# A change to a kernel

A Trainium2 kernel in raw Bass. Each change is traced through the code before it is run; then its result is given, and at the end why.

## The inputs

From the reference program:

~~~python
D_MODEL = 2048
BATCH = 1
SEQ = 256
DEPTH = 1
HEAD_DIM = 64
N_HEADS_SWA = 16
N_KV_SWA = 2
N_HEADS_FOX = 16
WINDOW = 128
BLOCK = 128
D_FF = 5632
CONV_WIDTH = 3
EPS = 1e-6
D_SWA = N_HEADS_SWA * HEAD_DIM
D_KV_SWA = N_KV_SWA * HEAD_DIM
D_FOX = N_HEADS_FOX * HEAD_DIM
D_MIX = D_SWA + D_FOX
D_IN = D_SWA + 2 * D_KV_SWA + 3 * D_FOX + N_HEADS_FOX
HEAD_DIM_2 = 128
DIL_PATTERNS = ((128, 1), (512, 4), (2048, 16))
A_HEADS_PER_GROUP = 4
A_HEADS = A_HEADS_PER_GROUP * len(DIL_PATTERNS)
A_OUT = A_HEADS_PER_GROUP * HEAD_DIM_2
B_HEADS = 8
B_WIDTH = B_HEADS * HEAD_DIM_2
MOBA_BLOCK = 256
MOBA_TOPK = 3
MOBA_CHUNK = 32
N_HEADS_TOTAL = A_HEADS + B_HEADS
N_BUCKETS = 32
MAX_DISTANCE = 2048
D_FF_2 = 4 * D_MODEL
SCALE = HEAD_DIM_2 ** -0.5
A_QKV = 3 * A_HEADS * HEAD_DIM_2
B_QKV = 3 * B_WIDTH
IN_WIDTH = A_QKV + B_QKV + 2 * D_MODEL
_drawn_inputs = setup_inputs
def setup_inputs(seed=0):
    out = dict(first_inputs(seed))
    for name, value in second_inputs(seed + 1).items():
        if name != "x":
            out[name + "_2"] = value
    return out
def setup_inputs(seed=0):
    import zlib
    import numpy as np
    out = dict(_drawn_inputs(seed))
    spreads = {}
    factors = {'conv_b': 3.313,
     'g_mix_2': 8.0,
     'q_norm_a_2': 8.0,
     'k_norm_a_2': 8.0,
     'q_norm_b_2': 8.0,
     'k_norm_b_2': 8.0,
     'g_mlp_2': 4.324}
    for name, (base, spread) in spreads.items():
        noise = np.random.default_rng([zlib.crc32(name.encode()), seed]).standard_normal(out[name].shape)
        drawn = base * np.exp(spread * noise) if base else spread * noise
        out[name] = __import__('jax').numpy.asarray(drawn.astype(out[name].dtype))
    for name, factor in factors.items():
        out[name] = (out[name] * factor).astype(out[name].dtype)
    return out
~~~

## The kernel

This version passes the check below. Parts that the changes do not touch are left out, as marked.

~~~python
from contextlib import ExitStack
import numpy as np
import concourse.bass as bass
from concourse import mybir
F32 = mybir.dt.float32
F32R = mybir.dt.float32r
ALU = mybir.AluOpType
ACT = mybir.ActivationFunctionType
AX = mybir.AxisListType
P = 128
T = 256
D = 2048
KT = D // P
# ... lines 14 to 16 left out
HD1 = 64
N_SWA = 16
N_KV = 2
N_FOX = 16
# ... lines 21 to 25 left out
A_HEADS = 12
A_SLOTS = 4
GROUPS = ((128, 1), (512, 4), (2048, 16))
B_HEADS = 8
N_BUCKETS = 32
MAX_DISTANCE = 2048
# ... lines 32 to 37 stand in the diff
AHEAD = 3
TOKENS = ("dn1_0", "dn1_1", "dn1_2", "dn2_0", "dn2_1", "dn2_2", "dn2_3")
TURNS = (7, 9, 11, 13)
WIDE = {"up1_0": 4, "up2_0": 3}
TOGETHER = 11
MIX_PARTS = (0, 16, 32, 36, 44)
# ... lines 44 to 47 left out
PARTS = 4
GROUPS_IN2 = 3 * A_SLOTS * HEADS_IT // PARTS
KG = 4
KPG = KT // KG
POINTS = 8
# ... lines 53 to 55 left out
    at = 0
# ... lines 57 to 77 left out
        at = POINTS * (g + 1) + late
# ... lines 79 to 82 left out
        it, s = divmod(h, HEADS_IT)
# ... lines 84 to 107 left out
CS = {}
# ... lines 109 to 115 left out
class Stage:
    def __init__(self, name, iters, units, blocks, mtiles, prev):
        self.name, self.iters, self.units, self.blocks, self.mtiles = name, iters, units, blocks, mtiles
        assert sum(mtiles) == (units * blocks if name != "mix2" else sum(4 * n for _, _, n in MIX_UNITS)) and blocks <= UNIT
        self.start = [sum(mtiles[:p]) for p in range(len(mtiles))]
        self.nm = len(mtiles)
# ... lines 122 to 124 left out
        self.prev = prev
        if prev:
            prev.next = self
        self.next = None
# ... lines 129 to 139 stand in the diff
    def t(self, it, p):
        return self.g(it, p) - self.copied - (3 * self.nm if self.name == TOKENS[-1] else 0)
# ... lines 142 to 153 left out
    def splits(self, p):
        until = self.start[p] // self.blocks + AHEAD if p < self.nm - 1 else self.units - 1 + AHEAD
        before = self.start[p - 1] // self.blocks + AHEAD if p else AHEAD - 1
        return range(before + 1, until + 1)
def make_stages():
# ... lines 159 to 165 stand in the diff
        add(f"up1_{c}", n // 2, 4, 16, [16] * 4)
# ... lines 167 to 176 left out
        self.eng, self.sem, self.per, self.base, self.n = eng, sem, per, index * per, 0
# ... lines 178 to 183 left out
def build(nc, dram, out):
    stages = make_stages()
    ST = {s.name: s for s in stages}
# ... lines 187 to 192 left out
    with ctx:
        def sb(name, shape, dt=F32):
            return ctx.enter_context(nc.sbuf_tensor(name, shape, dt))
        def sem(name):
            return ctx.enter_context(nc.semaphore(name))
        raw = sb("raw", [P, RAW_SLOTS, UNIT * P // 2])
        whi = sb("whi", [P, W_SLOTS, UNIT * P], F32R)
        wlo = sb("wlo", [P, W_SLOTS, UNIT * P], F32R)
        x = sb("x", [P, KT, T])
        y = sb("y", [P, KT, T])
        hS = sb("hS", [P, KT, 2 * T], F32R)
# ... lines 204 to 206 left out
        tab = sb("tab", [P, A_HEADS + B_HEADS + N_DIST])
        heads = sb("heads", [P, 5 * 2 * T])
        vN = sb("vN", [P, 5, 2, P])
        vT = sb("vT", [P, T])
        tmp = sb("tmp", [P, 2, T])
        bias5 = sb("bias5", [P, 5, T])
        sq = sb("sq", [P, 2 * T])
        sq2 = sb("sq2", [P, T])
# ... lines 215 to 217 left out
        og = sb("og", [P, 2, T])
        ms = sb("ms", [P, 8])
        rs = sb("rs", [P, 8])
# ... lines 221 to 225 left out
        nm = sb("nm", [P, 5, 2])
# ... lines 227 to 246 left out
        def in2_normed(h):
            return (sq[:, :], tmp[:, :, :].rearrange("p a t -> p (a t)"))[h % 2]
        def by_tokens(st, it):
# ... lines 250 to 255 stand in the diff
            w = tensor[:, slot, 0:n * 4 * P].rearrange("p (k m n) -> p k m n", k=n, m=4)
# ... lines 257 to 277 left out
        q_swa, q_fox, k_fox, k_swa = (hb(i) for i in range(4))
# ... lines 279 to 288 left out
        ident = cs[:, CS["ident"]:CS["ident"] + P]
        ones = cs[:, CS["ones"]:CS["ones"] + P]
        triu = cs[:, CS["triu"]:CS["triu"] + P]
        def cst(name, n=1):
            return cs[:, CS[name]:CS[name] + n]
        def par(name, k=0, n=1):
            o = PV[name]
            if isinstance(k, int):
                return pv[:, o + k:o + k + n]
            return pv[:, bass.ds(k + o, n)]
        G = [ctx.enter_context(nc.psum_tensor(f"G{i}", [P, 512], F32)) for i in range(2)]
        SB = [ctx.enter_context(nc.psum_tensor(f"SB{i}", [P, 512], F32)) for i in range(5)]
        MB = ctx.enter_context(nc.psum_tensor("MB", [P, 512], F32))
        landed = [sem(f"landed{i}") for i in range(RAW_SLOTS)]
        landed8 = [sem(f"landed_in2_{i}") for i in range(8)]
        hi_done, lo_done = sem("hi_done"), sem("lo_done")
        unit_used = sem("unit_used")
        mt_done = sem("mt_done")
        tmp_done = sem("tmp_done")
        summed = sem("summed")
        ev_done = sem("ev_done")
        gains_in, const_in, masks_in = sem("gains_in"), sem("const_in"), sem("masks_in")
# ... lines 311 to 313 left out
        rows_in_sb, rows_out, rows_ps = sem("rows_in_sb"), sem("rows_out"), sem("rows_ps")
        bias_used = sem("bias_used")
        h_ready, h_hi = sem("h_ready"), sem("h_hi")
        a_ready, a_hi = sem("a_ready"), sem("a_hi")
        half_set = sem("half_set")
        nsq, nfold, nsum, nms, npow, nbc, ncopy = (
            sem(f"norm_{n}") for n in ("sq", "fold", "sum", "ms", "pow", "spread", "copied"))
        s_mm, s_nm, s_exp, s_rden, s_norm = (sem(f"att1_{n}") for n in ("scores", "maxima", "exps", "recips", "probs"))
# ... lines 322 to 329 stand in the diff
        scores2 = sem("att2_scores")
        copied2_third = sem("att2_third_copied")
        hn_sq, hn_mm, hn_ms, hn_pow, hn_done, hn_k = (
            sem(f"head_norm_{n}") for n in ("sq", "turned", "ms", "pow", "done", "keys"))
        y_step, sqy, sqa, yg = sem("y_step"), sem("y_squared"), sem("squares_added"), sem("y_gained")
        u_scaled, conv_step, gelu_done, u_used, u_done = (
            sem(f"hidden_{n}") for n in ("scaled", "conv", "gelu", "product", "copied"))
# ... lines 337 to 347 left out
        NORM_IN = {"pre": 0, "up1_0": 4, "in2": 6, "up2_0": 7}
        GAIN = {0: "pre_mix", 1: "pre_ffn", 4: "g_mlp2"}
        FILL = {"pre": 0, "up1_0": 1, "out2": 3, "up2_0": 4}
        H_FROM = {"pre": 0, "up1_0": KT, "in2": 2 * KT, "out2": 4 * KT, "up2_0": 5 * KT}
        H_BASE = {f: H_FROM[name] for name, f in FILL.items()}
        NORM_AT = {n: i + 1 for i, n in enumerate((0, 1, 2, 3, 4, 6, 7))}
# ... lines 354 to 363 left out
            return tensor[:, bass.ds(i, 1), :].rearrange("p a t -> p (a t)")
# ... lines 365 to 375 stand in the diff
        def input_of(st, p):
            on_a = st.name == "out1" or st.name[:3] in ("dn1", "up2")
            return aS if on_a else hS
# ... lines 379 to 386 stand in the diff
                return (G[st.bank(0)], SB[2], SB[3], G[st.bank(1)])[p]
# ... lines 388 to 403 left out
        COPIED = {n: i + 1 for i, n in enumerate((0, 1, 2, 4, 7))}
# ... lines 405 to 421 left out
        def fold(eng, n, first, last):
            for i in range(first, last):
                if i:
                    eng.wait_ge(nfold, FOLD_BASE[n] + i)
                if i < 3:
                    eng.wait_ge(nsq, 4 * (n // 2 - 1 if n else 0) + i + 2)
                    dst, src = y[:, 0:4, :], y[:, 4 * i + 4:4 * i + 8, :]
                else:
                    h = 2 if i == 3 else 1
                    dst, src = y[:, 0:h, :], y[:, h:2 * h, :]
                eng.tensor_tensor(dst, dst, src, ALU.add).then_inc(nfold, 1)
        STEPS = {
            "in1": [("L3", 2, 2), ("S1", 0, 1), ("T0", 0, 1), ("E1", 0, 1), ("V", 1, 1), ("D1", 1, 1), ("O0", 1, 1),
                    ("R0", 1, 0), ("S0", 2, 0), ("T1", 2, 1), ("E0", 2, 0), ("D0", 3, 0),
# ... lines 436 to 442 stand in the diff
            STEPS[_n] = [("X0", 1, 0), ("X1", 2, 0), ("F0", 2, 0), ("X2", 3, 0), ("F1", 3, 0), ("G0", 3, 0),
# ... lines 444 to 465 left out
        def run_stage(eng, st, step, mtile, carry=True):
# ... lines 467 to 503 left out
        def _(sp):
            def load(st, it, k, halves=(0, 1)):
                for half in halves:
                    h = st.piece(it, k, half)
                    slot = st.landing(it, k, half) % RAW_SLOTS
                    a, b = (0, st.half) if half == 0 else (st.half, st.blocks)
                    if not (isinstance(it, int) and h < RAW_SLOTS):
                        sp.wait_ge(lo_done, h - (RAW_SLOTS - 1))
                    src = dram[st.name]
                    if st.name == "mix2":
                        r, c, n = MIX_UNITS[k]
                        rows = src.rearrange("(m r) p c -> m r p c", r=4)[it * 4 + 2 * half:it * 4 + 2 * half + 2, r]
                        sp.dma_start(raw[:, slot, 0:2 * n * P].rearrange("p (m c) -> p m c", m=2),
                                     rows[:, :, c * P:(c + n) * P].rearrange("m p c -> p m c")).then_inc(landed[slot], 16)
                        continue
                    if by_tokens(st, it if isinstance(it, int) else 0):
                        rows = src[bass.ds(it * 4 + 2 * half, 2)][:, :, 4 * k * P:4 * (k + 1) * P]
                        sp.dma_start(raw[:, slot, 0:(b - a) * P].rearrange("p (r c) -> p r c", r=2),
                                     rows.rearrange("r p c -> p r c")).then_inc(landed[slot], 16)
                        continue
# ... lines 524 to 529 stand in the diff
                for part in range(PARTS):
# ... lines 531 to 542 left out
            def load_x(j):
                sp.dma_start(x[:, 4 * j:4 * j + 4, :], xT_d[:, 4 * j:4 * j + 4, :]).then_inc(x_in[j], 16)
            m0 = CS["causal"]
# ... lines 546 to 557 stand in the diff
                    sp.wait_ge(rows_in_sb, 1)
                    sp.dma_start(bias_rows, bias5[0:A_HEADS + B_HEADS, :, :].rearrange(
# ... lines 560 to 566 stand in the diff
                                if turn:
                                    sp.wait_ge(bias_used, 5 * (turn - 1) + 3)
# ... lines 569 to 604 left out
        def w0(v):
            return not isinstance(v, int) or v > 0
        @block.tensor
        def _(pe):
            def mm(o, w, m, start, stop, half_first=False):
                return pe.matmul(o, w, m, start=start, stop=stop, skip_group_check=half_first)
# ... lines 611 to 802 left out
# ... lines 803 to 810 stand in the diff
                    pe.wait_ge(sig_done, 2 * ST["mix2"].iters)
# ... lines 812 to 826 left out
            def blocks(st, it, p, a, b):
# ... lines 828 to 834 left out
                def hooks_and_waits(kk):
                    if st.name == "out2" and first and (p, kk) == (0, 5):
                        pe.wait_ge(mix_c, ST["mix2"].iters + 2)
                        turn_mixed(ST["mix2"].iters - 1, (1,)).then_inc(mix_turned, 1)
                    if st.prev and st.prev.name == TOKENS[-2] and first and (p, kk) in ((1, 4), (2, 4)):
# ... lines 840 to 847 stand in the diff
                        norm_sums(NORM_IN[st.name])
# ... lines 849 to 857 left out
                def weights(kk):
                    k, within = divmod(st.start[p] + kk, st.blocks)
                    slot = (st.ubase + k) % W_SLOTS
# ... lines 861 to 867 stand in the diff
                def residue(kk):
                    return mm(acc_bank[:, T:], weights(kk)[2][1], X[:, first_block + kk, 0:T], kk == 0 and turned,
# ... lines 870 to 913 left out
            def in2_stage(st):
# ... lines 915 to 935 left out
                for h in range(1, GROUPS_IN2):
                    g = st.g(0, h)
                    for kk in range(KT):
# ... lines 939 to 952 left out
                        for half in range(2):
# ... lines 954 to 959 left out
                            if half == 0 and kk % KPG == 0:
                                one.then_inc(unit_used, 1)
                    end.then_inc(mt_done, 1)
            def norm_sums(n):
# ... lines 964 to 969 stand in the diff
                split_sum = n in (3, 7)
                for c in range(2):
                    total = (yT[:, c, 0:P] if n == 6 else
                             y[:, 0, c * P:(c + 1) * P] if src == "x" else acc[:, src, c * P:(c + 1) * P])
                    end = mm(SB[4 * c][:, 0:1], total, ones[:, 0:1], True, not split_sum)
                    if c == 0 and n == 3:
                        end.then_inc(unit_used, 1)
                if split_sum:
                    if n in FILL_IN:
                        idle_work(FILL_IN[n][0])
                    pe.wait_ge(sqy, KT if n == 3 else 2 * KT)
                    for c in range(2):
                        end = mm(SB[4 * c][:, 0:1], sq2[:, c * P:(c + 1) * P], ones[:, 0:1], False, True)
                end.then_inc(nsum, 1)
                if n in FILL_IN:
                    idle_work(FILL_IN[n][1])
# ... lines 986 to 996 left out
            def scores(b, it):
                q = 2 * it + b
                pe.wait_ge(ev_done, ST["in1"].g(it, 0 if b == 0 else 2) + 1)
                if w0(q - 1):
                    pe.wait_ge(t_copy, q - 1)
                qt, kt = (q_swa, k_swa) if b == 0 else (q_fox, k_fox)
                for par_ in range(2):
                    at = slice(64 * par_, 64 * par_ + 64)
                    bank = SB[2 * b + par_]
                    for o, qs, nk in ((bank[:, 0:P], slice(0, P), P), (bank[:, P:P + T], slice(P, T), T)):
                        end = mm(o, qt[at, qs], kt[at, 0:nk], True, True)
                end.then_inc(s_mm, 1)
# ... lines 1009 to 1012 left out
            def step(name, it):
                if name[:4] == "sums":
                    norm_sums(int(name[4]))
# ... lines 1016 to 1038 stand in the diff
                    pe.wait_ge(v_copy, it + 1)
# ... lines 1040 to 1092 left out
                elif name[0] == "O":
# ... lines 1094 to 1098 left out
                    for s in ss:
# ... lines 1100 to 1105 stand in the diff
            for st in stages:
# ... lines 1107 to 1117 stand in the diff
                    mix_stage(st)
# ... lines 1119 to 1121 left out
        def _(act):
            def split(st, it, k, halves=range(PARTS)):
# ... lines 1124 to 1200 left out
            def mtile(st, it, p, last):
# ... lines 1202 to 1219 left out
                if apart(st, p, last):
                    act.wait_ge(low_mm, APART.index(st.name) + 1)
                    act.wait_ge(ev_done, g - 1)
                    act.activation(tmp[:, st.bank(p), :], MB[:, 0:T], ACT.Copy).then_inc(tmp_done, 1)
                    if st.next and st.next.name in NORM_BEFORE:
# ... lines 1225 to 1242 stand in the diff
                        end = act.activation(probs[s][:, cols], probs[s][:, cols], ACT.Exp, bias=nm[:, m, n:n + 1],
# ... lines 1244 to 1250 left out
            def step(name, it):
# ... lines 1252 to 1277 left out
                elif name[0] == "F":
                    if ST_NOW[1][:3] == "up2":
                        p = int(name[1])
                        i = KT * int(ST_NOW[1][4]) + it * 4 + p
                        act.wait_ge(r_done, i + 1)
# ... lines 1283 to 1293 stand in the diff
                    q = 2 * it + b
# ... lines 1295 to 1356 left out
                elif name[0] == "O":
                    b, ss = GROUP[name[1]]
                    act.wait_ge(outputs2, 3 * it + b + 1)
                    act.activation(tile_of(aS, it if b == 0 else A_SLOTS + 2 * it + b - 1)[:, 0:T], MB[:, 0:T],
                                   ACT.Copy).then_inc(a_hi, 1)
            def spread(n):
# ... lines 1363 to 1368 stand in the diff
                        wait_x(act, n, t)
                        act.activation(hS[:, t, 0:T], x[:, t, :], ACT.Copy, scale=par(GAIN[f], t)).then_inc(h_hi, 1)
                def squares(j):
                    act.activation(y[:, 4 * j:4 * j + 4, :], x[:, 4 * j:4 * j + 4, :], ACT.Square).then_inc(nsq, 1)
                if f == 0:
# ... lines 1374 to 1387 stand in the diff
                        squares(j)
# ... lines 1389 to 1422 left out
            for st in stages:
                if st.name in NORM_BEFORE:
                    split(st, 0, AHEAD, range(1, PARTS))
                if st.name in ("pre", "up1_0"):
# ... lines 1427 to 1437 stand in the diff
                    mix_stage(st)
# ... lines 1439 to 1441 left out
        def _(dve):
            def split(st, it, k, halves=range(PARTS)):
                slot = st.slot(it, k)
                if st.name == "in2":
                    h_w, l_w = (w[:, slot, :].rearrange("p (k c n) -> p k c n", k=KPG, c=PARTS) for w in (whi, wlo))
                    for part in halves:
                        j = st.piece(it, k, part) - st.pbase
                        dve.wait_ge(hi_done, st.piece(it, k, part) + 1)
                        dve.tensor_tensor(l_w[:, :, part, :], raw8[:, IN2_SLOT(j), :].rearrange("p (k n) -> p k n", k=KPG),
                                          h_w[:, :, part, :].bitcast(F32), ALU.subtract).then_inc(lo_done, 1)
                    return
                for half in [h for h in halves if h < 2]:
                    h0 = st.landing(it, k, half)
                    a, b = (0, st.half) if half == 0 else (st.half, st.blocks)
                    dve.wait_ge(hi_done, st.piece(it, k, half) + 1)
                    if by_tokens(st, it):
                        dve.tensor_tensor(group_weights(wlo, slot, half, depth(st, k)), group_raw(h0 % RAW_SLOTS, depth(st, k)),
                                          group_weights(whi, slot, half, depth(st, k)).bitcast(F32), ALU.subtract).then_inc(lo_done, 1)
                        continue
                    dve.tensor_tensor(wlo[:, slot, a * P:b * P], raw[:, h0 % RAW_SLOTS, 0:(b - a) * P],
                                      whi[:, slot, a * P:b * P].bitcast(F32), ALU.subtract).then_inc(lo_done, 1)
# ... lines 1463 to 1504 left out
                def lows(half, j):
                    for t in range(4 * j, 4 * j + 4):
                        dve.wait_ge(h_hi, H_FROM["in2"] + KT * half + t + 1)
                        dve.scalar_tensor_tensor(hS[:, t, T + half * P:T + (half + 1) * P], x[:, t, half * P:(half + 1) * P],
                                                 par("g_mix2", t), hS[:, t, half * P:(half + 1) * P].bitcast(F32),
                                                 ALU.mult, ALU.subtract).then_inc(h_ready, 1)
# ... lines 1511 to 1603 left out
            def read_out(st, it, p):
                g = st.g(it, p)
                A = accumulator(st, it, p)[:, 0:T]
                B = tmp[:, st.bank(p), :]
                dve.wait_ge(tmp_done, st.t(it, p) + 1)
                def add_to(dest):
                    dve.tensor_tensor(dest, A, B, ALU.add).then_inc(ev_done, 1)
# ... lines 1611 to 1616 stand in the diff
                    dve.tensor_tensor(dest, A, B, ALU.add).then_inc(summed, 1)
                    times_rms(dest)
# ... lines 1619 to 1640 stand in the diff
                    else:
# ... lines 1642 to 1677 left out
            def step(name, it):
# ... lines 1679 to 1684 left out
                elif name[0] == "H":
                    m = it * 4 + int(name[1])
# ... lines 1687 to 1695 stand in the diff
# ... lines 1696 to 1843 left out
            def norm(n):
                _, width = NORMS[n]
                dve.wait_ge(nsum, NORM_AT[n])
                for c in range(2):
                    end = dve.tensor_scalar(ms[:, c:c + 1], SB[4 * c][:, 0:1], 1.0 / width, EPS, ALU.mult, ALU.add)
                end.then_inc(nms, 1)
# ... lines 1850 to 1853 left out
            def fill_x(f, n):
                if n:
# ... lines 1856 to 1867 left out
                    for t in range(done, KT):
# ... lines 1869 to 1879 stand in the diff
# ... lines 1880 to 1918 left out
                for pair in range(2):
                    t = MIX_KEPT + 2 * pair
                    dve.wait_ge(h_hi, H_FROM["out2"] + t + 2)
                    dve.tensor_tensor(hS[:, t:t + 2, T:], (SB[0], SB[4])[pair][:, :].rearrange("p (m t) -> p m t", m=2),
                                      hS[:, t:t + 2, 0:T].bitcast(F32), ALU.subtract).then_inc(h_ready, 2)
                look_ahead(st, st.iters - 1, st.units - 1)
            dve.wait_ge(gains_in, 16)
# ... lines 1926 to 1931 stand in the diff
            for st in stages:
# ... lines 1933 to 1941 left out
                if st.name in ("pre", "up1_0"):
# ... lines 1943 to 1952 stand in the diff
# ... lines 1953 to 1973 left out
# ... lines 1974 to 1979 stand in the diff
                pool.wait_ge(nms, NORM_AT[n])
                pool.tensor_tensor(rs[:, 0:2], ms[:, 0:2], nhalf[:, 0:2], ALU.pow).then_inc(npow, 1)
            def step(name, it):
                st = ST_NOW[3]
                if name[0] == "Y":
                    before = {"out1": 0, "out2": 1}[st]
# ... lines 1986 to 2023 left out
            def forget_bands(iters):
# ... lines 2025 to 2027 left out
                for it in range(iters):
                    if it:
                        pool.wait_ge(pos_done, 2 * it)
# ... lines 2031 to 2036 stand in the diff
# ... lines 2037 to 2070 left out
    for half in range(2):
# ... lines 2072 to 2116 left out
    rows = np.concatenate([swa_tile(j) for j in range(8)] + [np.arange(o_k, D)])
    wo = w_out[rows]
    d["out1"] = as_units([cols(wo, m) for m in range(KT)], 16)
    at = 0
# ... lines 2121 to 2150 left out
    tab = np.zeros((P, A_HEADS + B_HEADS + N_DIST), np.float32)
# ... lines 2152 to 2162 left out
    dram = {n: nc.dram_tensor(f"in_{n}", v.shape, F32, kind="ExternalInput").ap() for n, v in arrays.items()}
# ... lines 2164 to 2167 left out
~~~

## The check

Each version is built for the chip and then run in the instruction-level simulator with its race detector on. The run must end, and the outputs must be finite and agree with the reference within bounds. A version can fail by a data race, a semaphore race, a deadlock, NaN or inf, wrong values, a read of memory that it has not written, or a refusal by the build. The simulator fills memory that was never written with NaN and refuses most reads of bytes that still belong to an earlier tile.

## Change 1, to the kernel above

~~~diff
--- before.py
+++ after.py
@@ -32,6 +32,8 @@
 FF2 = 4 * D
 F2T = FF2 // P
 N_DIST = 384
+PRE_COLS = 2 * N_KV * HD1 + N_FOX
+PRE_RUN = 2
 RAW_SLOTS = 4
 W_SLOTS = 4
 UNIT = 16
@@ -129,11 +131,11 @@
         self.bank0 = (prev.bank0 + prev.nm * (1 if prev.nm % 2 and prev.iters == 1 else 0)) % 2 if prev else 0
         self.half = (blocks + 1) // 2
         self.pieces = PARTS if name == "in2" else 2
-        self.copied = (prev.copied + (prev.iters * prev.nm if prev.name in TOKENS + ("mix2",) else 0)) if prev else 0
+        self.copied = (prev.copied + (prev.iters * prev.nm if prev.name in TOKENS + ("mix2", "pre") else 0)) if prev else 0
         self.pbase = prev.pbase + prev.iters * prev.units * prev.pieces if prev else 0
         self.rbase = prev.rbase + (0 if prev.name == "in2" else 2 * prev.iters * prev.units) if prev else 0
         self.wide = name in ("up1_0", "up2_0")
-        self.scaled = {"pre": 3, "in1": 4}.get(name, 4 if name[:3] == "up2" else 0)
+        self.scaled = {"in1": 4}.get(name, 4 if name[:3] == "up2" else 0)
         self.sbase = prev.sbase + prev.iters * prev.scaled if prev else 0
     def g(self, it, p):
         return it * self.nm + (self.gbase + p)
@@ -159,7 +161,7 @@
     out = []
     def add(*a):
         out.append(Stage(*a, out[-1] if out else None))
-    add("pre", 1, 3, 16, [16] * 3)
+    add("pre", 1, 4, 16, [16] * 4)
     add("in1", 8, 4, 16, [16] * 4)
     add("out1", 4, 4, 16, [8, 8] * 4)
     for c, n in enumerate(CHUNKS1):
@@ -250,6 +252,21 @@
             return st.name == "mix2" or st.name in TOKENS and (st.name != TOKENS[-1] or it < 3)
         def token_banks(it):
             return (SB[2], SB[3]) if it % 2 == 0 else (SB[0], SB[4])
+        def pre_banks():
+            return SB[2], SB[3]
+        def pre_weights(tensor, j):
+            at = j % 2 * PRE_RUN * PRE_COLS
+            return tensor[:, j // 2, at:at + PRE_RUN * PRE_COLS].rearrange("p (k c) -> p k c", k=PRE_RUN)
+        def pre_columns(tensor, j, gates):
+            w = pre_weights(tensor, j)
+            if gates:
+                return w[:, :, 2 * P:PRE_COLS]
+            return w[:, :, 0:2 * P].rearrange("p k (u n) -> p u k n", u=2)
+        def pre_raw(j, gates):
+            r = raw[:, j % RAW_SLOTS, 0:3 * PRE_RUN * P].rearrange("p (u k n) -> p u k n", u=3, k=PRE_RUN)
+            if gates:
+                return r[:, 2, :, 0:N_FOX]
+            return r[:, 0:2, :, :]
         def depth(st, k):
             return MIX_UNITS[k][2] if st.name == "mix2" else 4
         def group_weights(tensor, slot, half, n):
@@ -322,8 +339,10 @@
         t_mm, t_copy, o_mm, o_sq, o_acc, og_done = (
             sem(f"att1_{n}") for n in ("turned", "copied", "outputs", "squares", "added", "gained"))
         pos_done, v_mm, v_copy = sem("pos_done"), sem("v_turned"), sem("v_copied")
+        k_mm, k_copy = sem("k_turned"), sem("k_copied")
+        gate_hi, gate_lo = sem("gate_weights_hi"), sem("gate_weights_lo")
         smax_c, pre_c = sem("maxima_step"), sem("sink_added")
-        z_c, lf_mm, lf_copy, c_mm, c_done = (sem(f"forget_{n}") for n in ("step", "turned", "copied", "summed", "ready"))
+        z_c, lf_copy, c_mm, c_done = (sem(f"forget_{n}") for n in ("step", "placed", "summed", "ready"))
         forget_out, forget_in = sem("forget_rows_out"), sem("forget_rows_in")
         maxima2, exps2, recips2, probs2, turned2, copied2, outputs2, join2 = (
             sem(f"att2_{n}") for n in ("maxima", "exps", "recips", "probs", "turned", "copied", "outputs", "join"))
@@ -365,11 +384,11 @@
         def splits_when(st, it, p, last):
             if isinstance(it, int) and (st.name, it) in (("out2", 0), ("up1_0", 1), ("up1_0", 2)):
                 return "after"
-            if isinstance(it, int) and (st.name, it, p) == ("in1", 0, 2):
+            if isinstance(it, int) and (st.name, it, p) in (("in1", 0, 0), ("in1", 0, 2)):
                 return "after"
             if isinstance(it, int) and it == 0 and st.name == "out1":
                 return "after"
-            return "after" if is_wide(st, it) and p == WIDE[st.name] - 1 or st.name == "pre" and p else "before"
+            return "after" if is_wide(st, it) and p == WIDE[st.name] - 1 else "before"
         APART = ("out1", "out2", f"dn2_{F2T // KT - 1}")
         def apart(st, p, last):
             return last and p == st.nm - 1 and st.name in APART
@@ -379,8 +398,6 @@
         def is_wide(st, it):
             return st.wide and isinstance(it, int) and it == 0
         def accumulator(st, it, p):
-            if st.name == "pre" and p == 2:
-                return SB[2]
             if is_wide(st, it) and st.name == "up1_0":
                 return (G[st.bank(0)], G[st.bank(1)], SB[2], SB[3])[p]
             if is_wide(st, it):
@@ -436,7 +453,7 @@
                     ("O1", 3, 1), ("R1", 3, 3)],
         }
         CARRIED = {
-            "in1": ("in1", {1: ("P1", "L2"), 1.5: ("P2",), 2.5: ("P3",)}),
+            "in1": ("in1", {1: ("P0",), 1.5: ("P2", "L2", "P5"), 2: ("P1",), 2.5: ("P4", "P3")}),
             "out1": ("in1", {0: ("K0", "S1", "T0", "J0", "E1"), 0.5: ("O0", "V", "D1", "K1"), 1: ("sums1", "T1"), 1.5: ("spread1", "O1", "J1"),
                              2: ("sums2",), 2.5: ("spread2",)})}
         for _n in [s.name for s in stages if s.name.startswith("up")]:
@@ -524,6 +541,13 @@
                     row = it * st.units + k
                     src = src[row] if isinstance(row, int) else src[bass.ds(row, 1)].rearrange("a p c -> (a p) c")
                     sp.dma_start(raw[:, slot, 0:(b - a) * P], src[:, a * P:b * P]).then_inc(landed[slot], 16)
+            def load_pre(j):
+                if j >= RAW_SLOTS:
+                    sp.wait_ge(lo_done, j - (RAW_SLOTS - 1))
+                    sp.wait_ge(gate_lo, j - (RAW_SLOTS - 1))
+                dst = raw[:, j % RAW_SLOTS, 0:3 * PRE_RUN * P].rearrange("p (u c) -> p u c", u=3)
+                sp.dma_start(dst, dram["pre"].rearrange("u p c -> p u c")[:, :, j * PRE_RUN * P:(j + 1) * PRE_RUN * P]
+                             ).then_inc(landed[j % RAW_SLOTS], 16)
             def load_in2(k):
                 st = ST["in2"]
                 g, kg = divmod(k, KG)
@@ -546,12 +570,11 @@
             taps = PV["conv"]
             sp.dma_start(pv[:, 0:taps], pv_d[:, 0:taps]).then_inc(gains_in, 16)
             load_x(0)
-            load(stages[0], 0, 0, (0,))
-            load_x(1)
-            load(stages[0], 0, 0, (1,))
-            load_x(2)
-            load_x(3)
-            load(stages[0], 0, 1)
+            for j in range(4):
+                if j:
+                    load_x(j)
+                load_pre(2 * j)
+                load_pre(2 * j + 1)
             sp.dma_start(cs[:, 0:m0], cs_d[:, 0:m0]).then_inc(const_in, 16)
             for st in stages:
                 if st.name == "out1":
@@ -560,7 +583,7 @@
                         "h a b -> h (a b)")[:, 0:N_DIST]).then_inc(rows_out, 16)
                     sp.wait_ge(rows_out, 16)
                 def one(it):
-                    for k in range(2 if st.name == "pre" else 0, st.units):
+                    for k in range(0 if st.name != "pre" else st.units, st.units):
                         if st.name == "in2":
                             turn, at = divmod(k, 3 * HEADS_IT)
                             if at == (5 if turn else 0):
@@ -803,8 +826,8 @@
             def bank_free(st, it, p):
                 g = st.g(it, p)
                 f = g - 1
-                if st.name == "pre" and p == 2:
-                    f = 0
+                if st.name == "in1" and isinstance(it, int) and it == 0 and p < 2:
+                    return
                 if st.name == "up1_0" and isinstance(it, int) and it == 1 and p < 2:
                     f = g - 3
                 if st.name == "out2" and isinstance(it, int) and it == 0 and p < 2:
@@ -840,8 +863,8 @@
                         turn_back(3, p - 1)
                     if st.name == TOKENS[-1] and p == 0 and kk in (6, 12):
                         turn_back(2, kk // 12)
-                    if st.name == "pre" and p == 2 and kk == 8:
-                        norm_sums(NORM_IN["pre"])
+                    if st.name == "in1" and first and (p, kk) in ((1, 4), (1, 10)):
+                        (norm_sums if kk == 4 else norm_spread)(NORM_IN["pre"])
                     if st.name == "up1_0" and isinstance(it, int) and it == 1 and (p, kk) in ((0, 6), (0, 13)):
                         (norm_sums if kk == 6 else norm_spread)(NORM_IN[st.name])
                     if spreads and st.name == "up2_0" and kk == 0:
@@ -861,7 +884,7 @@
                     return k, within, [w[:, slot, within * P:(within + 1) * P] for w in (whi, wlo)]
                 whole = (a, b) == (0, n) and not short_rows(st, it, p)
                 run = n if whole else RUN
-                turned = whole and st.name not in ("pre", "in1") and p % 2 == 1
+                turned = whole and st.name != "in1" and p % 2 == 1
                 def leading(kk):
                     return mm(acc_bank[:, :], weights(kk)[2][0], X[:, first_block + kk, :], kk == 0 and not turned,
                               kk == n - 1 and (turned or not whole), turned)
@@ -964,6 +987,7 @@
                 src, _ = NORMS[n]
                 if n == 0:
                     pe.wait_ge(const_in, 16)
+                    mm(pre_banks()[1][:, 3 * P:3 * P + N_FOX], par("bf").to_broadcast([P, P]), ident[:, 0:N_FOX], True, True)
                 pe.wait_ge(*ACC_DONE[n])
                 if n == 1:
                     pe.wait_ge(v_copy, ST["in1"].iters + 1)
@@ -1016,23 +1040,25 @@
                 elif name[:6] == "spread":
                     norm_spread(int(name[6]))
                 elif name == "P1":
-                    pe.wait_ge(ev_done, ST["pre"].g(0, 1) + 1)
+                    pe.wait_ge(ev_done, ST["pre"].nm)
                     for c in range(2):
-                        end = pe.transpose(MB[:, c * P:(c + 1) * P], vT[:, c * P:(c + 1) * P], ident)
-                    end.then_inc(v_mm, 1)
-                elif name == "P2":
-                    pe.wait_ge(z_c, 6)
-                    pe.wait_ge(rows_in_sb, 1)
-                    for c in range(2):
-                        end = pe.transpose(SB[4][:, c * P:(c + 1) * P], sq[:, T + c * P:T + (c + 1) * P], ident)
-                    end.then_inc(lf_mm, 1)
+                        end = pe.transpose(MB[:, c * P:(c + 1) * P], sq[:, c * P:(c + 1) * P], ident)
+                    end.then_inc(k_mm, 1)
+                    pe.wait_ge(masks_in, 48)
+                    mm(SB[4][0:A_HEADS + B_HEADS, 0:N_DIST], tab[0:N_BUCKETS + 4, 0:A_HEADS + B_HEADS],
+                       tab[0:N_BUCKETS + 4, A_HEADS + B_HEADS:], True, True).then_inc(rows_ps, 1)
+                elif name == "P4":
+                    pe.wait_ge(k_copy, 1)
+                    scores(0, 0)
                 elif name == "P3":
                     pe.wait_ge(lf_copy, 1)
+                    pe.wait_ge(rows_in_sb, 1)
                     mm(SB[4][:, 0:P], og[:, 0, 0:P], triu, True, True)
                     mm(SB[4][:, P:T], og[:, 0, 0:P], ones, True, False)
                     mm(SB[4][:, P:T], og[:, 0, P:T], triu, False, True).then_inc(c_mm, 1)
                 elif name in ("S0", "S1") and ST_NOW[0] == "in1":
-                    scores(int(name[1]), it)
+                    if name == "S1" or not isinstance(it, int) or it:
+                        scores(int(name[1]), it)
                 elif name == "V":
                     pe.wait_ge(ev_done, ST["in1"].g(it, 3) + 1)
                     pe.wait_ge(c_done, 1)
@@ -1100,6 +1126,24 @@
                         mm(MB[:, 0:T], vN[:, s, 0, :], probsT[s][:, 0:T], s == ss[0], False)
                         end = mm(MB[:, P:T], vN[:, s, 1, :], probsT[s][:, T:T + P], False, s == ss[-1])
                     end.then_inc(outputs2, 1)
+            def pre_stage(st):
+                for j in range(2 * st.units):
+                    first = j * PRE_RUN
+                    for kk in range(first, first + PRE_RUN):
+                        if kk == first:
+                            pe.wait_ge(lo_done, j + 1)
+                            pe.wait_ge(gate_lo, j + 1)
+                        pe.wait_ge(h_ready, H_FROM["pre"] + kk + 1)
+                        hi, lo = (pre_weights(w, j)[:, kk - first, :] for w in (whi, wlo))
+                        for half in range(2):
+                            o = pre_banks()[half][:, 0:PRE_COLS]
+                            h, l = (hS[:, kk, at + half * P:at + (half + 1) * P] for at in (0, T))
+                            one = mm(o, h, hi, kk == 0, False)
+                            if kk == first and half == 0 and j in (2, 4, 6):
+                                one.then_inc(unit_used, 1)
+                            mm(o, h, lo, False, False)
+                            end = mm(o, l, hi, False, kk == KT - 1)
+                end.then_inc(mt_done, st.nm)
             pe.wait_ge(gains_in, 16)
             for _ in range(20):
                 mm(SB[3][:, 0:P], pv[:, 0:P], pv[:, 0:P], True, True)
@@ -1107,11 +1151,10 @@
                 for n in NORM_BEFORE.get(st.name, ()):
                     norm_sums(n)
                     norm_spread(n)
-                if st.name == "in1":
-                    pe.wait_ge(masks_in, 48)
-                    mm(SB[4][0:A_HEADS + B_HEADS, 0:N_DIST], tab[0:N_BUCKETS + 4, 0:A_HEADS + B_HEADS],
-                       tab[0:N_BUCKETS + 4, A_HEADS + B_HEADS:], True, True).then_inc(rows_ps, 1)
                 ST_NOW[0] = st.name
+                if st.name == "pre":
+                    pre_stage(st)
+                    continue
                 if st.name == "in2":
                     in2_stage(st)
                 elif st.name == "mix2":
@@ -1225,18 +1268,15 @@
                         split(st.next, 0, AHEAD, (0,))
                     return
                 act.wait_ge(mt_done, g + 1)
-                if w0(g - 1):
+                if w0(g - 1) and not (st.name == "in1" and isinstance(it, int) and it == 0 and p < 2):
                     act.wait_ge(ev_done, g - 1)
                 scale = HD1 ** -0.5 if st.name == "in1" and p < 2 else 1.0
                 act.activation(tmp[:, st.bank(p), :], accumulator(st, it, p)[:, T:], ACT.Copy, scale=scale).then_inc(tmp_done, 1)
+                if st.name == "in1" and isinstance(it, int) and (it, p) == (0, 0):
+                    spread(NORM_IN["pre"])
                 if when == "after":
                     if (st.name, p) != ("out1", 0):
                         splits(st, it, p, last)
-                if st.name == "pre" and p == 2:
-                    act.wait_ge(z_c, 2)
-                    act.activation(sq2[:, :], sq2[:, :], ACT.Exp).then_inc(z_c, 1)
-                    act.wait_ge(z_c, 3)
-                    act.activation(sq2[:, :], sq2[:, :], ACT.Ln, bias=1.0).then_inc(z_c, 1)
             def exps(slots, nms_):
                 for s, m in zip(slots, nms_):
                     for n, cols in ((0, slice(0, P)), (1, slice(P, P + T))):
@@ -1283,11 +1323,20 @@
                         act.activation(tile_of(hS, it * 4 + p)[:, 0:T], cv[p], ACT.Copy).then_inc(a_hi, 1)
                 elif name in ("K0", "K1"):
                     split(ST["out1"], 0, AHEAD, (int(name[1]),))
-                elif name == "P1":
-                    act.wait_ge(v_mm, 1)
-                    act.activation(vN[:, 0, :, :].rearrange("p a b -> p (a b)"), MB[:, 0:T], ACT.Copy).then_inc(v_copy, 1)
+                elif name == "P5":
+                    act.wait_ge(k_mm, 1)
+                    act.activation(k_swa, MB[:, 0:T], ACT.Copy).then_inc(k_copy, 1)
+                    act.wait_ge(rows_ps, 1)
+                    act.activation(bias5[0:A_HEADS + B_HEADS, :, :].rearrange("h a b -> h (a b)")[:, 0:N_DIST],
+                                   SB[4][0:A_HEADS + B_HEADS, 0:N_DIST], ACT.Copy).then_inc(rows_in_sb, 1)
+                elif name == "P2":
+                    e = sq2[:, 0:2 * N_FOX]
+                    act.wait_ge(z_c, 3)
+                    act.activation(e, e, ACT.Exp).then_inc(z_c, 1)
+                    act.wait_ge(z_c, 4)
+                    act.activation(e, e, ACT.Ln, bias=1.0).then_inc(z_c, 1)
                 elif name == "V":
-                    act.wait_ge(v_mm, it + 2)
+                    act.wait_ge(v_mm, it + 1)
                     act.activation(vN[:, 1, :, :].rearrange("p a b -> p (a b)"), SB[4][:, 0:T], ACT.Copy).then_inc(v_copy, 1)
                 elif ST_NOW[1] == "in1" and name[0] == "S":
                     b = int(name[1])
@@ -1363,6 +1412,9 @@
                 src, _ = NORMS[n]
                 act.wait_ge(nbc, SPREAD_AT[n])
                 act.activation(rsb[:, src if n in (1, 2) else 0, :], SB[1][:, 0:T], ACT.Copy).then_inc(ncopy, 1)
+            def split_pre(j):
+                act.wait_ge(landed[j % RAW_SLOTS], 16 * (j // RAW_SLOTS + 1))
+                act.activation(pre_columns(whi, j, False), pre_raw(j, False), ACT.Copy).then_inc(hi_done, 1)
             def fill_x(f, n):
                 def leading(j):
                     for t in range(4 * j, 4 * j + 4):
@@ -1374,14 +1426,16 @@
                     act.wait_ge(gains_in, 16)
                     for j in range(4):
                         leading(j)
-                        if j < 2:
-                            split(stages[0], 0, 0, (j,))
-                    split(stages[0], 0, 1)
+                        split_pre(2 * j)
+                        split_pre(2 * j + 1)
                     squares(0)
+                    split(ST["in1"], 0, 0, (0,))
                     squares(1)
-                    split(stages[0], 0, 2)
+                    split(ST["in1"], 0, 0, (1,))
                     squares(2)
                     squares(3)
+                    split(ST["in1"], 0, 1)
+                    split(ST["in1"], 0, 2)
                 else:
                     for j in range(4):
                         leading(j)
@@ -1427,11 +1481,9 @@
                     fill_x(FILL[st.name], NORM_IN[st.name])
                 if st.name == "in2":
                     cross()
-                if st.name == "in1":
-                    act.wait_ge(rows_ps, 1)
-                    act.activation(bias5[0:A_HEADS + B_HEADS, :, :].rearrange("h a b -> h (a b)")[:, 0:N_DIST],
-                                   SB[4][0:A_HEADS + B_HEADS, 0:N_DIST], ACT.Copy).then_inc(rows_in_sb, 1)
                 ST_NOW[1] = st.name
+                if st.name == "pre":
+                    continue
                 if st.name == "in2":
                     in2_stage(st)
                 elif st.name == "mix2":
@@ -1611,6 +1663,8 @@
                 def times_rms(dest):
                     if st.name in NORM_IN and isinstance(it, int) and it == 0 and p == 0:
                         dve.wait_ge(ncopy, COPIED[NORM_IN[st.name]])
+                    if st.name == "in1" and isinstance(it, int) and it == 0 and p == 0:
+                        dve.wait_ge(ncopy, COPIED[NORM_IN["pre"]])
                     dve.wait_ge(summed, it * st.scaled + (st.sbase + p + 1))
                     dve.tensor_tensor(dest, dest, rsb[:, 0, :], ALU.mult).then_inc(ev_done, 1)
                 def scaled_to(dest):
@@ -1619,22 +1673,7 @@
                 def self_wait():
                     dve.wait_ge(ev_done, g + 1)
                 name = st.name
-                if name == "pre":
-                    if p < 2:
-                        scaled_to((k_swa, vT[:, :])[p])
-                    else:
-                        z, lf = sq[:, 0:T], sq[:, T:2 * T]
-                        scaled_to(z)
-                        self_wait()
-                        dve.wait_ge(masks_in, 48)
-                        dve.tensor_scalar(z, z, par("bf"), None, ALU.add).then_inc(z_c, 1)
-                        dve.wait_ge(z_c, 1)
-                        dve.scalar_tensor_tensor(sq2[:, :], z, -1.0, z, ALU.mult, ALU.min).then_inc(z_c, 1)
-                        dve.wait_ge(z_c, 4)
-                        dve.scalar_tensor_tensor(lf, z, 0.0, sq2[:, :], ALU.min, ALU.subtract).then_inc(z_c, 1)
-                        dve.wait_ge(z_c, 5)
-                        dve.tensor_scalar(lf, lf, cst("sgn"), None, ALU.mult).then_inc(z_c, 1)
-                elif name == "in1":
+                if name == "in1":
                     if p < 2:
                         dve.scalar_tensor_tensor((q_swa, q_fox)[p], A, HD1 ** -0.5, B, ALU.mult, ALU.add).then_inc(summed, 1)
                         times_rms((q_swa, q_fox)[p])
@@ -1687,9 +1726,10 @@
                     low_part(tile_of(aS, m), m, 4)
                 elif name in ("J0", "J1"):
                     split(ST["out1"], 0, AHEAD, (int(name[1]),))
+                elif name == "P0":
+                    scaled_values()
                 elif name == "L2":
-                    dve.wait_ge(lf_mm, 1)
-                    dve.tensor_copy(og[:, 0, :], SB[4][:, 0:T]).then_inc(lf_copy, 1)
+                    placed_forgets()
                 elif name == "L3":
                     dve.wait_ge(c_mm, 1)
                     dve.tensor_scalar(b_fox, SB[4][:, 0:T], cst("mB"), cst("cB"), ALU.mult, ALU.add).then_inc(c_done, 1)
@@ -1869,11 +1909,48 @@
                         low_part(hS[:, t, :], t, f)
                     c.end()
                     return
-                for j in range(4):
+                def lows(j):
                     for t in range(4 * j, 4 * j + 4):
                         low_part(hS[:, t, :], t, f)
-                    if j < 2:
-                        split(stages[0], 0, 0, (j,))
+                for j in range(4):
+                    lows(j)
+                    split_pre(2 * j)
+                    split_pre(2 * j + 1)
+            def split_pre(j):
+                dve.wait_ge(hi_done, j + 1)
+                dve.tensor_tensor(pre_columns(wlo, j, False), pre_raw(j, False), pre_columns(whi, j, False).bitcast(F32),
+                                  ALU.subtract).then_inc(lo_done, 1)
+            def scaled_keys():
+                dve.wait_ge(mt_done, ST["pre"].nm)
+                dve.wait_ge(npow, NORM_AT[0])
+                for half in range(2):
+                    end = dve.tensor_scalar(sq[:, half * P:(half + 1) * P], pre_banks()[half][:, 0:P], rs[:, half:half + 1],
+                                            None, ALU.mult)
+                end.then_inc(ev_done, ST["pre"].nm)
+            def scaled_values():
+                z, bf = sq[:, T:T + 2 * N_FOX], sq[:, T + 4 * N_FOX:T + 5 * N_FOX]
+                dve.tensor_copy(bf, pre_banks()[1][:, 3 * P:3 * P + N_FOX]).then_inc(z_c, 1)
+                for half in range(2):
+                    end = dve.tensor_scalar(vN[:, 0, half, :], pre_banks()[half][:, P:2 * P], rs[:, half:half + 1],
+                                            None, ALU.mult)
+                end.then_inc(v_copy, 1)
+                dve.wait_ge(z_c, 1)
+                for half in range(2):
+                    end = dve.scalar_tensor_tensor(z[:, half * N_FOX:(half + 1) * N_FOX], pre_banks()[half][:, 2 * P:PRE_COLS],
+                                                   rs[:, half:half + 1], bf, ALU.mult, ALU.add)
+                end.then_inc(z_c, 1)
+                dve.wait_ge(z_c, 2)
+                dve.scalar_tensor_tensor(sq2[:, 0:2 * N_FOX], z, -1.0, z, ALU.mult, ALU.min).then_inc(z_c, 1)
+            def placed_forgets():
+                z, lf = (sq[:, T + i * 2 * N_FOX:T + (i + 1) * 2 * N_FOX] for i in range(2))
+                dve.wait_ge(z_c, 5)
+                dve.scalar_tensor_tensor(lf, z, 0.0, sq2[:, 0:2 * N_FOX], ALU.min, ALU.subtract).then_inc(z_c, 1)
+                dve.wait_ge(z_c, 6)
+                rows = og[:, 0, :].rearrange("p (h a c) -> p h a c", h=2, a=2)
+                of = lf.rearrange("p (h f) -> p h f", h=2).unsqueeze(2).to_broadcast([P, 2, 2, N_FOX])
+                for at, sign in ((0, -1.0), (32, 1.0)):
+                    end = dve.tensor_scalar(rows[:, :, :, at:at + N_FOX], of, sign, None, ALU.mult)
+                end.then_inc(lf_copy, 1)
             def mix_stage(st):
                 def gated(p, half):
                     return dve.tensor_tensor(gate(p, half), gate(p, half), mix_banks(2 + p)[half][:, :], ALU.mult)
@@ -1926,6 +2003,7 @@
             dve.tensor_scalar(nsink[:, :], par("sinks", 0, N_SWA), -1.0, None, ALU.mult)
             dve.tensor_scalar(gqs[:, 0:1], par("qa"), HD2 ** -0.5, None, ALU.mult)
             dve.tensor_scalar(gqs[:, 1:2], par("qb"), HD2 ** -0.5, None, ALU.mult)
+            dve.memset(og[:, 0, :], 0.0)
             dve.memset(acc[:, :, :], 0.0).then_inc(prep, 1)
             dve.wait_ge(prep, 1)
             n_memset = 1
@@ -1943,10 +2021,17 @@
                     n = NORM_IN[st.name]
                     fill_x(FILL[st.name], n)
                     if st.name == "pre":
-                        split(st, 0, 1)
+                        split(st.next, 0, 0, (0,))
                         fold(dve, n, 0, 1)
-                        split(st, 0, 2)
-                        fold(dve, n, 1, 5)
+                        split(st.next, 0, 0, (1,))
+                        fold(dve, n, 1, 2)
+                        split(st.next, 0, 1, (0,))
+                        fold(dve, n, 2, 5)
+                        split(st.next, 0, 1, (1,))
+                        norm(n)
+                        split(st.next, 0, 2)
+                        scaled_keys()
+                        continue
                     if st.name == "up1_0":
                         fold(dve, n, 0, 3)
                         split(st, 0, AHEAD + 1)
@@ -1974,6 +2059,13 @@
         def _(pool):
             pool.memset(nhalf[:, :], -0.5).then_inc(half_set, 1)
             pool.wait_ge(half_set, 1)
+            def gate_weights():
+                for j in range(KT // PRE_RUN):
+                    hi, lo = pre_columns(whi, j, True), pre_columns(wlo, j, True)
+                    pool.wait_ge(landed[j % RAW_SLOTS], 16 * (j // RAW_SLOTS + 1))
+                    pool.tensor_copy(hi, pre_raw(j, True)).then_inc(gate_hi, 1)
+                    pool.wait_ge(gate_hi, j + 1)
+                    pool.tensor_tensor(lo, pre_raw(j, True), hi.bitcast(F32), ALU.subtract).then_inc(gate_lo, 1)
             def mtile(st, it, p, last):
                 pass
             def power(n):
@@ -2031,6 +2123,8 @@
                     rows = bass.AP(forget_rows.tensor, 2 * it * T, [[0, P], [1, 2 * T]])
                     pool.dma_start(forget, rows).then_inc(forget_in, 16)
             for st in stages:
+                if st.name == "pre":
+                    gate_weights()
                 if st.name == "in1":
                     forget_bands(st.iters)
                 for n in (1, 2) if st.name == "out1" else NORM_BEFORE.get(st.name, ()):
~~~

### Trace

1. Hunks in order.
   - Constants: PRE_COLS = 2\*2\*64+16 = 272, PRE_RUN = 2.
   - Stage: `copied` now counts pre, `scaled` drops it, and pre becomes 4 units and 4 m-tiles.
   - Helpers: SB[2]/SB[3] banks, weight views in whi/wlo, raw views.
   - Semaphores: k_mm, k_copy, gate_hi and gate_lo come, lf_mm goes.
   - splits_when, accumulator and CARRIED (P0, P2, L2, P5, P1, P4, P3) change.
   - SP: `load_pre` over four raw slots; `one` skips pre.
   - PE: bank_free, norm 0 inside in1 m-tile 1, the bf matmul into SB[3][:,384:400], new P steps, `pre_stage`.
   - ACT: skipped ev_done wait, spread, P5/P2, V's count, split_pre, new fill order.
   - DVE: split_pre, scaled_keys, scaled_values, placed_forgets, og memset.
   - Pool: gate_weights reads raw and writes whi/wlo.

2. Stage sizes. sum(mtiles) = 64 = 4\*16, so the assert holds. Pieces are 4\*2 = 8, equal to 8 hi_done and 8 lo_done increments (j = 0..7). in1 has pbase 8 and gbase 4. mt_done rises by 4 and ev_done by 4 in scaled_keys. The counts agree.

3. Weight views. For j=0, slot 0, columns 0..543; j=1, slot 0, 544..1087; j=7, slot 3, 544..1087, inside 2048. The raw slot holds 3\*2\*128 = 768 of 1024 floats; gates sit in [512,768). ACT and DVE use the first 512. Each region has a writer before PE reads it, which waits `lo_done, j + 1` and `gate_lo, j + 1`.

4. unit_used. Increments at j = 2, 4, 6 give 3, and the matmul at each marks earlier slots finished, since the Trainium skill's TensorE page says matmuls complete in program order. Splits of in1 units 0, 1, 2 need three freed slots. Could ACT block before PE gets there? It performs every leading and split_pre first, so PE can finish pre. No cycle.

5. Does norm 0 inside in1 stall? DVE splits in1 units 0 and 1 before `norm(n)`, so PE can pass m-tile 0 and reach (1,4). The sums release norm, then Pool's power; (1,10) spreads; ACT's spread follows the copy for (0,0). DVE's scaled_keys needs mt_done 4 and npow 1. In m-tile 0, times_rms waits the copied spread, which PE reaches without an ev_done wait because bank_free returns for p < 2. The chain advances.

6. z_c. The bf copy gives 1, z gives 2, the min step 3; ACT waits 3, Exp gives 4, waits 4, Ln gives 5; DVE waits 5, gives 6, waits 6. Regions sq[256:288], [288:320] and [320:336] are disjoint. The bf matmul precedes the nsum increment that DVE awaited, and its bank is no longer accumulated into. bf was copied to SBUF, so `scalar_tensor_tensor` has one PSUM tensor input. Where PV puts bf relative to `taps` is left out; no finding rests on it.

7. SB[4] and MB. P1 waits ev_done 4, after DVE read the norm sums. The rows matmul writes SB[4], ACT P5 reads it, and P3 waits rows_in_sb before rewriting. P4 waits k_copy, which follows ACT's spread read of SB[1]. scores(1,0) waits ev_done of m-tile 2, whose DVE read comes after P0's reads of SB[2]/SB[3]. v_copy: DVE's first increment precedes ACT's V, which lies behind c_done. These close.

8. og. The memset precedes the prep increment and wait; placed_forgets writes columns 0..15 and 32..47 of each 64-wide quarter, the rest staying zero. P3 waits lf_copy. Each byte has a writer.

9. Raw slots now have a third reader, Pool. Within pre, `load_pre` for j = 4 waits lo_done 1 and gate_lo 1; for j = 7 both are 4. So SP's highest gate_lo wait is 4, proving only pieces 0..3 were consumed by Pool.

10. What guards in1's first loads? In `load` the only wait is `sp.wait_ge(lo_done, h - (RAW_SLOTS - 1))`. For h = 8 the slot is 0 and the wait is lo_done 5. That proves DVE finished split_pre(4), which waits hi_done 5; neither waits on gate_lo. Meanwhile Pool reads slot 0 for j = 4 through `pre_raw(j, True)`, columns 512.. and 640.., in tensor_copy and tensor_tensor. The in1 half is 8 blocks, 1024 floats, so the DMA writes those columns.

11. Does another path supply gate_lo 5 for h = 8? in1's h = 8 follows the pre loads; the printed start of the stage loop waits only at out1, and `one` is empty for pre. PE's consumption of j = 4 would prove gate_lo 5, but SP does not wait on it. DVE's lo_done 5 rests on h_hi, hi_done and landed, none of which supplies gate_lo 5. The same holds for h = 9 (lo_done 6, slot 1), 10 (7) and 11 (8, slot 3), against Pool's j = 5, 6, 7. For h = 12, lo_done 9 depends on ACT's in1 split and unit_used 1, which prove only gate_lo up to 4. Some SP lines are left out, but gate_lo is new, so no unchanged line can name it.

12. The mirror case, whi/wlo gate columns being overwritten by in1 splits: ACT waits unit_used, PE waited gate_lo for those pieces, so that reuse is ordered. The gap is confined to raw.

13. Forecast. Arithmetic, counts and banks trace through without a stall. The load of in1 pieces 8..11 into raw slots whose gate columns Pool may still be reading has no ordering on the printed lines. Pool's work is small and may usually finish early, but the race detector should report the unordered DMA write against the Pool read. A data race is expected first.

Verdict before the run: it fails with a data race (chance of passing: 24 in 100).

### Result

The version failed with a data race.

~~~text
RaceCondition: Single-core race (core 0)
WRITE(raw) without proper synchronization with prior op READ(raw) which is Pool instruction #16, but this WRITE is only synchronized with Pool instructions through #14. The current op is SDMA packets on HWDGE queue of SP (qSPDynamicHW) engines 0,1,2,3,4,5,6,7,8,9,10,11,12,13,14,15 (#17 on engine 0).
Prior Instruction I-23191 :  PL TensorTensor wait:S[gate_weights_hi]>=5 out=[dt.float32r@wlo_set+4352:[[8192, 128], [272, 2], [1, 16]]] in=[dt.float32@raw_set+512:[[4096, 128], [128, 2], [1, 16]], dt.float32@whi_set+4352:[[8192, 128], [272, 2], [1, 16]]] op=AluOpType.subtract  update:S[gate_weights_lo]++1
Current Instruction I-93 :  SP DMACopy out=[dt.float32@raw_set:[[4096, 128], [1, 1024]], R64[SP_bcreg0_lo:SP_bcreg0_hi]] in=[dt.float32@in_in1_set:R[SP_tmp_91][[2048, 128], [1, 1024]], R64[SP_bcreg0_lo:SP_bcreg0_hi]] queue=qSPDynamicHW mode=Copy oob_is_err=True cce_op=AluOpType.bypass single_packet=False ant_dge_precooked=True  update:S[landed0]+=16
~~~

## Trying a fix

Steps 10 and 11 found this fault. Pool instruction #16 is j = 4's `tensor_tensor`, which updates `gate_lo` to 5; the SP write is covered only through Pool #14. SP needs `gate_lo` 8 before in1 reuses any raw slot, which also covers j = 5 to 7.

~~~diff
--- before.py
+++ after.py
@@ -577,4 +577,5 @@
                 load_pre(2 * j + 1)
             sp.dma_start(cs[:, 0:m0], cs_d[:, 0:m0]).then_inc(const_in, 16)
+            sp.wait_ge(gate_lo, KT // PRE_RUN)
             for st in stages:
                 if st.name == "out1":
~~~

All eight `gate_lo` increments now precede every in1 load, so Pool's raw reads and its `landed` waits are finished. `gate_weights` depends only on pre pieces already issued by SP, so the wait closes no cycle, and 8 is exactly the final count. The chief remaining risk is a second fault that the first hid: the earlier `par("bf")` read lost its `masks_in` wait, and its place in `pv` is left out. Ordering elsewhere traced cleanly. Chance of passing: 72 in 100.

The patched version passed the check.

The pass confirms that the wait for `gate_lo` 8 orders Pool's gate reads before in1's loads without a deadlock; the patched version was not run on a chip. It cures the fault with more order than needed: "SP needs `gate_lo` 8 before in1 reuses any raw slot" is too strong, since pieces 8, 9, 10 and 11 need 5, 6, 7 and 8. The overlap of the earlier loads with Pool's last pieces is given up.

## Why change 1 failed

The deciding rule comes from the message and the code: a slot may be refilled only by a write that is ordered after all its readers, here by a wait on each or by one that implies them. Before the change the readers of a raw slot in pre were DVE, as printed, and ACT, by inference, since the body of its `split` is left out. DVE's `lo_done` followed ACT's `hi_done`, so the one wait in `load` covered both.

A chip could be harmed too. The Trainium skill's DMA page says semaphore waits happen only on the issuing sequencer before dispatch, so a late Pool could read in1 weights: its `tensor_tensor` would then form a wrong low part, and a late `tensor_copy` a wrong high part. Not run.

The trace in hindsight. The decisive steps are 9 to 11, and they hold. The first result settles step 11's doubt about the omitted SP lines for slot 0: none ordered the pair. Pieces 9 to 11 follow the same arithmetic but were not reported; the patched version's wait covers them as well. Step 2's gbase of 4, step 6's place of bf and ACT's wait on `unit_used` in steps 11 and 12 rested on left-out lines; the pass shows no fault at any of them. Step 13's remark that Pool may usually finish early is a guess.

To carry over. When a change gives a ring slot an additional reader, check every load that refills the slot, including the next stage's first ones, for a wait that implies the new reader has finished.
